# A change to a kernel

A Trainium2 kernel in raw Bass. Each change is traced through the code before it is run; then its result is given, and at the end why.

## The inputs

From the reference program:

~~~python
D_MODEL = 1024
BATCH = 1
SEQ = 2048
DEPTH = 1
CHUNK = 64
EPS = 1e-6
NEG = -1e30
A_HEADS = 8
A_KV_HEADS = 2
A_HEAD_DIM = 64
A_WINDOW = 128
A_WIN_CHUNKS = A_WINDOW // CHUNK
B_HEADS = 8
B_HEAD_DIM = 64
B_KV_RANK = 128
IDX_HEADS = 8
IDX_DIM = 64
TOPK_MAX = 256
Q_BLOCK = 128
REL_BUCKETS = 32
REL_MAX_DIST = 128
N_BIAS_HEADS = A_HEADS + B_HEADS
D_FF = ((-(-8 * D_MODEL // 3)) + 255) // 256 * 256
A_Q_W = A_HEADS * A_HEAD_DIM
A_KV_W = A_KV_HEADS * A_HEAD_DIM
B_Q_W = B_HEADS * B_HEAD_DIM
IDX_Q_W = IDX_HEADS * IDX_DIM
SPLITS = [A_Q_W, A_KV_W, A_KV_W, B_Q_W, B_KV_RANK, IDX_Q_W, IDX_DIM, IDX_HEADS, D_MODEL, D_MODEL]
D_IN = sum(SPLITS)
kernel_name = "hybrid_swa_sink_dsa_gated_trunk"
_drawn_inputs = setup_inputs
def setup_inputs(seed: int = 0) -> dict:
    key = jax.random.key(seed)
    ks = jax.random.split(key, 20)
    f32 = jnp.float32
    def nrm(k, shape, scale):
        return jax.random.normal(k, shape, f32) * scale
    def gain(k, shape):
        return 1.0 + 0.02 * jax.random.normal(k, shape, f32)
    return {
        "x": jax.random.normal(ks[0], (BATCH, SEQ, D_MODEL), f32),
        "norm1_g": gain(ks[1], (DEPTH, D_MODEL)),
        "w_in": nrm(ks[2], (DEPTH, D_MODEL, D_IN), D_MODEL ** -0.5),
        "rel_bias": nrm(ks[3], (REL_BUCKETS, N_BIAS_HEADS), 0.5),
        "sinks": nrm(ks[4], (DEPTH, A_HEADS), 0.5),
        "kv_norm_g": gain(ks[5], (DEPTH, B_KV_RANK)),
        "w_uk": nrm(ks[6], (DEPTH, B_KV_RANK, B_HEAD_DIM), B_KV_RANK ** -0.5),
        "w_uv": nrm(ks[7], (DEPTH, B_KV_RANK, B_HEAD_DIM), B_KV_RANK ** -0.5),
        "w_branch_a": nrm(ks[8], (DEPTH, A_Q_W, D_MODEL), A_Q_W ** -0.5),
        "w_branch_b": nrm(ks[9], (DEPTH, B_Q_W, D_MODEL), B_Q_W ** -0.5),
        "w_out": nrm(ks[10], (DEPTH, D_MODEL, D_MODEL), D_MODEL ** -0.5),
        "norm2_g": gain(ks[11], (DEPTH, D_MODEL)),
        "w_ffn_gate": nrm(ks[12], (DEPTH, D_MODEL, D_FF), D_MODEL ** -0.5),
        "w_ffn_up": nrm(ks[13], (DEPTH, D_MODEL, D_FF), D_MODEL ** -0.5),
        "w_ffn_down": nrm(ks[14], (DEPTH, D_FF, D_MODEL), D_FF ** -0.5),
        "norm_f_g": gain(ks[15], (D_MODEL,)),
    }
def setup_inputs(seed=0):
    import zlib
    import numpy as np
    out = dict(_drawn_inputs(seed))
    spreads = {}
    factors = {'norm1_g': 5.125, 'sinks': 8.0, 'kv_norm_g': 8.0, 'norm2_g': 3.851, 'norm_f_g': 2.862}
    for name, (base, spread) in spreads.items():
        noise = np.random.default_rng([zlib.crc32(name.encode()), seed]).standard_normal(out[name].shape)
        drawn = base * np.exp(spread * noise) if base else spread * noise
        out[name] = __import__('jax').numpy.asarray(drawn.astype(out[name].dtype))
    for name, factor in factors.items():
        out[name] = (out[name] * factor).astype(out[name].dtype)
    return out
~~~

## The kernel

This version passes the check below. Parts that the changes do not touch are left out, as marked.

~~~python
import numpy as np
import concourse.bass as bass
from concourse import mybir
from contextlib import ExitStack
P = 128
ROWS = 512
JT = ROWS // P
HEADS, HD = 8, 64
KVH = 2
NEG = -1e30
EPS = 1e-6
LOWEST = -3e38
# ... lines 13 to 20 left out
    def made(self, sem, key, by=1):
        self.now[sem.name] = self.now.get(sem.name, 0) + by
        self.seen[(sem.name, key)] = self.now[sem.name]
        return by
    def n(self, sem, key):
        return self.known.get((sem.name, key), 1)
def trunk_program(nc, io, known):
# ... lines 28 to 30 left out
    SEQ, D = x.shape[1], x.shape[2]
    DFF = io["w_ffn_gate"].shape[2]
    NB = SEQ // ROWS
    KT = D // P
# ... lines 35 to 40 left out
    n, made = C.n, C.made
    w_in = io["w_in"][0]
    COL = dict(aq=0, ak=512, av=640, bq=768, lat=1280, iq=1408, ikw=1920, gate=1992)
    with ExitStack() as ctx:
        top = (nc.sbuf_base + 63) // 64 * 64
        place = [top]
        def at(name, shape, dt, offset):
            return nc.alloc_sbuf_tensor_at(name, shape, dt, offset=offset)
        def new(name, shape, dt):
            size = int(np.prod(shape[1:])) * (2 if dt == bf16 else 4)
            offset = place[0]
            place[0] += (size + 31) // 32 * 32
            return at(name, shape, dt, offset)
        def region(size):
            offset = place[0]
            place[0] += size
# ... lines 57 to 60 left out
        split_at = place[0]
        WHI = [new(f"WHI{i}", [P, SLOTS, P], f32r) for i in range(2)]
        WLO = [new(f"WLO{i}", [P, SLOTS, P], f32r) for i in range(2)]
        zone = place[0]
# ... lines 65 to 72 left out
        G1, G2 = (new(s, [P, KT], f32) for s in ("G1", "G2"))
# ... lines 74 to 84 left out
        place[0] += (split_at - place[0]) % 512
        rO, r1, rQ, rM, r3 = region(8192), region(32768), region(16384), region(16384), region(32768)
        rX, rK, rT = region(40960), region(16384), region(16384)
        assert place[0] <= nc.sbuf_usable_end, place[0] - nc.sbuf_usable_end
# ... lines 89 to 99 left out
        HThi, HTlo = at("HThi", [P, KT, ROWS], f32r, r3), at("HTlo", [P, KT, ROWS], f32r, r3 + 16384)
# ... lines 101 to 118 left out
        QH = dict(a=at("QA", [P, HEADS, ROWS], f32r, rX), b=at("QB", [P, HEADS, ROWS], f32r, rM))
# ... lines 120 to 148 left out
        H2hi, H2lo = at("H2hi", [P, KT, ROWS], f32r, rQ), at("H2lo", [P, KT, ROWS], f32r, rM)
        GL = at("GL", [P, 2, 2, ROWS], f32, rM)
        M1 = at("M1", [P, 2, ROWS], f32, rM + 8192)
        MGhi, MGlo = at("MGhi", [P, KT, ROWS], f32r, r3), at("MGlo", [P, KT, ROWS], f32r, r3 + 16384)
# ... lines 153 to 155 left out
        def sem(name):
            return ctx.enter_context(nc.semaphore(name))
# ... lines 158 to 164 left out
        bank_full, logits_full, trans_full = sem("bank_full"), sem("logits_full"), sem("trans_full")
        x_in = [sem(f"x_in{j}") for j in range(JT)]
        xr_in = [sem(f"xr_in{j}") for j in range(JT)]
        ss_ready, x_scaled, sq_ready = sem("ss_ready"), sem("x_scaled"), sem("sq_ready")
        var_ready, std_ready, rinv_ready = sem("var_ready"), sem("std_ready"), sem("rinv_ready")
        h_ready, h_hi, h_split = sem("h_ready"), sem("h_hi"), sem("h_split")
        q_hi, q_ready = sem("q_hi"), sem("q_ready")
        k_hi, k_ready, kw_ready, iw_ready = sem("k_hi"), sem("k_ready"), sem("kw_ready"), sem("iw_ready")
        lat_ready, lat_norm, lat_hi, lat_split = sem("lat_ready"), sem("lat_norm"), sem("lat_hi"), sem("lat_split")
        v_hi, v_ready, vat_ready, carried = sem("v_hi"), sem("v_ready"), sem("vat_ready"), sem("carried")
        kat_ready = sem("kat_ready")
        q_out = [sem(f"q_out{i}") for i in range(2)]
        ak_out, va_out, kb_out, vb_out, sc_out = (sem(s) for s in ("ak_out", "va_out", "kb_out", "vb_out", "sc_out"))
        a_in, b_in, sc_in = sem("a_in"), sem("b_in"), sem("sc_in")
        relu_ready, score_added, score_ready = sem("relu_ready"), sem("score_added"), sem("score_ready")
        topk_step, dropped, mask_ready = sem("topk_step"), sem("dropped"), sem("mask_ready")
        threshold_set, tiles_counted = sem("threshold_set"), sem("tiles_counted")
        found_ready, tile_signed, big_set, root_loaded = sem("found_ready"), sem("tile_signed"), sem("big_set"), sem("root_loaded")
        gate_ready = sem("gate_ready")
        gate_out = [sem(f"gate_out{i}") for i in range(2)]
        gate_in = [[sem(f"gate_in{i}{s}") for s in "ab"] for i in range(2)]
        gate_first = [[sem(f"gate_first{i}{s}") for s in "ab"] for i in range(2)]
        masked, negmax, probs, values_done = sem("masked"), sem("negmax"), sem("probs"), sem("values_done")
        x_copied, sink_ready, sums_whole = sem("x_copied"), sem("sink_ready"), sem("sums_whole")
        inverted, fold_set = sem("inverted"), sem("fold_set")
        pt_hi, pt_ready = sem("pt_hi"), sem("pt_ready")
        o_step, o_ready, ot_ready = sem("o_step"), sem("o_ready"), sem("ot_ready")
        sum_out, o_added, o_scaled, o_folded, o_last = (sem(s) for s in ("sum_out", "o_added", "o_scaled", "o_folded", "o_last"))
        sum_in, x_shifted = [sem(f"sum_in{i}") for i in range(2)], [sem(f"x_shifted{i}") for i in range(2)]
        oh_ready, os_ready = sem("oh_ready"), [sem(f"os_ready{s}") for s in range(2)]
        gated, merged, m_hi, m_split = sem("gated"), sem("merged"), sem("m_hi"), sem("m_split")
        silu_ready, ff_ready, ff_hi, ff_split = (sem(s) for s in ("silu_ready", "ff_ready", "ff_hi", "ff_split"))
        rows_added, rows_squared = sem("rows_added"), sem("rows_squared")
        rows_normed = [sem(f"rows_normed{i}") for i in range(2)]
        late_normed = sem("late_normed")
        gf_in, y_ready = sem("gf_in"), sem("y_ready")
        near_in, near_v = sem("near_in"), [sem(f"near_v{i}") for i in range(2)]
        near_scored, near_masked, near_negmax, near_probs = (sem(s) for s in ("near_scored", "near_masked", "near_negmax", "near_probs"))
        near_turned, near_hi, near_ready, near_valued = (sem(s) for s in ("near_turned", "near_hi", "near_ready", "near_valued"))
        near_copied, near_summed, near_inverted = sem("near_copied"), sem("near_summed"), sem("near_inverted")
        near_normed, near_kept = sem("near_normed"), sem("near_kept")
        tabb_in, vb_in, comb_ready = sem("tabb_in"), sem("vb_in"), sem("comb_ready")
        out_done = [sem(f"out_done{j}") for j in range(JT)]
        LOW4 = [t[:, h * ROWS:(h + 1) * ROWS] for t in LP for h in range(2)]
        PLACES = BANK + LOW4
        def bank(key):
            return PLACES[C.known.get(("place", key), 0)]
        def in_tiles(t):
            return t[:, :].rearrange("p (e q) -> p e q", e=4)
        def rows_bank(stage, b, half, j):
            return bank((*stage, b, half, j))
        def rows_job(stage, b, half, q, j):
            return (*stage, b, half, q) if j == JT - 1 else (*stage, b, half, q, j)
        def scores_bank(u, c):
            return bank(("lg", u)) if u[0:2] == (0, "b") else logits((u, c))
        def logits(key):
            return LP[C.known.get(("place", key), 0) // 2 % 2]
        def trans(key):
            return in_tiles(bank(key))
        def weights(w, rows, c0, width=P):
            return w[rows[0] * P:(rows[-1] + 1) * P, c0:c0 + width].rearrange("(k p) c -> p k c", p=P)
        def proj_jobs(b, kind, tiles, width=P):
            return [((kind, b, m), weights(w_in, range(KT), COL[kind] + m * P, width)) for m in range(tiles)]
        def ffn_jobs(b, part):
            jobs = []
            for i in part:
                jobs.append((("fg", b, i), weights(io["w_ffn_gate"][0], range(KT), i * P)))
                jobs.append((("fu", b, i), weights(io["w_ffn_up"][0], range(KT), i * P)))
# ... lines 233 to 236 left out
        def projections(b):
            jobs = proj_jobs(b, "iq", ET) + proj_jobs(b, "ikw", 1, HD + HEADS) + proj_jobs(b, "lat", 1)
            jobs += proj_jobs(b, "av", 1) + proj_jobs(b, "ak", 1) + proj_jobs(b, "aq", ET) + proj_jobs(b, "bq", ET)
            return jobs + proj_jobs(b, "gate", 2 * KT)
        BRANCHES = [(m + i, s) for m in range(0, KT, 2) for s in range(2) for i in range(2)]
        def output_jobs(b):
            jobs = []
            for m in range(0, KT, 2):
                for s, w in enumerate(("w_branch_a", "w_branch_b")):
                    jobs.append((("br", b, m + 1, s), weights(io[w][0], range(ET), m * P, 2 * P)))
            jobs += row_jobs(("wo",), b, io["w_out"][0], range(KT))
# ... lines 248 to 252 left out
        SECOND += [("gate", m) for m in range(2 * KT)]
# ... lines 254 to 269 left out
        PAIRS = JT * HEADS // 2
# ... lines 271 to 284 left out
        def first_at(b, kind, p):
            return all_groups(b).index((kind, p, 0))
        def end_at(b, kind, p):
            return all_groups(b).index(last_group(b, kind, p)[1:])
        def quad_end(b, kind, q):
            return end_at(b, kind, 2 * q + 1)
# ... lines 291 to 299 left out
        def mask_times(b):
            times = [first_at(b, "a", p) - 6 for p in range(PAIRS)] if b == 0 else []
            for p in range(PAIRS):
                steps = 2 * len(chunks_of(pair_heads(b, "b", p)[0][1]))
                for m in range(steps):
                    early = (steps - 1 - m) * len(groups(b, "b", p)) // steps
                    times.append(first_at(b, "b", p) - 4 - (early if p else (steps - 1 - m) * 2 // steps))
            return rising(times)
        def score_times(b):
            times = [first_at(b, "a", p) - 9 for p in range(PAIRS)] if b == 0 else []
            masks, ring, k = mask_times(b)[len(times):], 2 if b else 4, 0
            for p in range(PAIRS):
                for _, u, _ in pair_heads(b, "b", p):
                    for c, w in chunks_of(u):
                        count = len(halves(c, w))
                        for a in range(count):
                            late, soon = masks[k] - (3 if p else 2) - (count - 1 - a), masks[k] - 1
                            times.append(late if k < ring else min(max(late, masks[k - ring]), soon))
                        k += 1
            return rising(times)
        def exp_times(b):
            times = [first_at(b, "a", p) - 4 for p in range(PAIRS)] if b == 0 else []
            for p in range(PAIRS):
                i, count = first_at(b, "b", p), len(groups(b, "b", p))
                times += [i - (4 if count > 3 else 3), i - 2]
                if len(chunks_of(pair_heads(b, "b", p)[0][1])) > 1:
                    times += [i, i + (2 if count > 6 else 1)]
            return rising(times)
        def due(times, i):
            return sum(t == i for t in times)
        LASTQ = PAIRS // 2 - 1
        def sums_at(b, kind, q):
# ... lines 332 to 344 stand in the diff
            return 13 if NEAR_FIRST[q] % 4 == 1 else 12
        def pair_place(b, key):
            if b + 1 == NB or key[0] not in ("fg", "fu"):
                return None, None
            k = [key[2] in part for part in PARTS].index(True)
            return k, 2 * (key[2] - PARTS[k][0]) + (key[0] == "fu")
        def near_values_load(b, key):
            k, place = pair_place(b, key)
            for q in NEAR[k] if k is not None else ():
                if place == max(NEAR_FIRST[q], 0) // 2 + 3:
                    return q
            return None
        def near_load(b, key):
            if b + 1 == NB:
                return None
            if key == ("wo", b, 0, 0):
                return NEAR[0][0]
            for k in range(1, len(PARTS)):
                if key == ("fd", PARTS[k - 1][0], b, 0, 0):
                    return NEAR[k][0]
            k, place = pair_place(b, key)
            for q in NEAR[k][1:] if k is not None else ():
                if place == NEAR_FIRST[q - 1] // 2 + 4:
                    return q
# ... lines 369 to 403 left out
        def _(sp):
# ... lines 405 to 408 left out
            def load_constants():
# ... lines 410 to 413 left out
                for i, (dst, src) in enumerate(consts):
                    made(const_in, i, 16)
                    sp.dma_start(dst, src, allow_slow_non_contiguous=True).then_inc(const_in, 16)
# ... lines 417 to 429 left out
            def spill(key):
                kind, b, m = key
                rows = slice(b * ROWS, (b + 1) * ROWS)
                if kind == "iq" and m == 0 and b + 1 < NB:
                    sp.wait_ge(bank_full, n(bank_full, ("xt", b, KT - 1)))
# ... lines 435 to 455 left out
                if kind == "gate" and m == 2 * KT - 1 and 0 < b < NB - 1:
# ... lines 457 to 485 left out
            def load_scores(b, j):
                w = width_of(b, j)
                made(sc_in, (b, j), 16)
                sp.dma_start(SCD[:, j, 0:w], io["scd"][b, j, :, 0:w]).then_inc(sc_in, 16)
# ... lines 490 to 493 left out
            def load_near(b, q):
                j, g = q // 2, q % 2
                if q:
                    sp.wait_ge(near_scored, n(near_scored, (b, q - 1)))
                elif b > 1:
                    sp.wait_ge(near_scored, n(near_scored, (b - 1, len(NEAR_FIRST) - 1)))
                made(near_in, (b, q), 64)
                keys = slice(b * ROWS + (j - 1) * P, b * ROWS + (j + 1) * P)
                for i in range(2):
                    sp.dma_start(NK[i][:, :].bitcast(f32), io["akd"][i, :, g, keys]).then_inc(near_in, 16)
                    sp.dma_start(NQ[:, 2 * i:2 * i + 2, :].bitcast(f32),
                                 io["qsp"][0, b, 2 * g + i].rearrange("p (s r) -> p s r", s=2)[:, :, j * P:(j + 1) * P]
                                 ).then_inc(near_in, 16)
            def load_near_values(b, q):
                j, g = q // 2, q % 2
                if q > 1:
                    sp.wait_ge(near_valued, n(near_valued, (b, 2 * q - 3)))
                made(near_v[q % 2], (b, q), 16)
                t = b * JT + j
                sp.dma_start(NV[q % 2][:, :, :].bitcast(f32), io["vad"][:, t - 1:t + 1, g * P:(g + 1) * P]).then_inc(near_v[q % 2], 16)
            def load_tables():
                for r in range(2):
                    sp.wait_ge(q_out[r], n(q_out[r], QUERIES[-2 + r]))
                sp.wait_ge(ak_out, n(ak_out, (NB - 1, 1)))
                sp.wait_ge(ftab_out, 256)
                load_table(0, TABA, tab_in, 0)
                load_table(1, TABB, tabb_in, 0)
            def hand_sums(b, q):
                j, g = q // 2, q % 2
                sp.wait_ge(inverted, n(inverted, (b, "b", q)))
                made(sum_out, (b, q), 16)
                sp.dma_start(io["rsd"][b, j, 4 * g:4 * g + 4, :].rearrange("h r -> r h"), RS[:, j, 4 * g:4 * g + 4],
                             allow_slow_non_contiguous=True).then_inc(sum_out, 16)
            def load_sums(b, q):
                j, g = q // 2, q % 2
                sp.wait_ge(sum_out, n(sum_out, (b, q)))
                if q >= 2:
                    sp.wait_ge(o_scaled, n(o_scaled, (b, q - 2)))
                made(sum_in[q % 2], (b, q), 32)
                for s in range(2):
                    sp.dma_start(RR[q % 2][s * HD:(s + 1) * HD, :, :],
                                 io["rsd"][b, j, 4 * g:4 * g + 4, :].rearrange("(e s) r -> s e r", s=2)[s].partition_broadcast(HD)
                                 ).then_inc(sum_in[q % 2], 16)
            def shift_halves(b, q):
                sp.wait_ge(x_copied, n(x_copied, (b, "b", q)))
                if q >= 2:
                    sp.wait_ge(o_scaled, n(o_scaled, (b, q - 2)))
                made(x_shifted[q % 2], (b, q), 64)
                j, g = q // 2, q % 2
                for s in range(2):
                    own, other = (XV[q % 2][i * HD:(i + 1) * HD, :, :].rearrange("d (e s) r -> d e s r", s=2)[:, :, s, :]
                                  for i in (s, 1 - s))
                    r = slice(s * HD, (s + 1) * HD)
                    sp.dma_start(XZ[q % 2][r, :, :], other).then_inc(x_shifted[q % 2], 16)
                    sp.dma_start(OTB[r, 2 * g:2 * g + 2, j * P:(j + 1) * P], own).then_inc(x_shifted[q % 2], 16)
            def first_attention(t):
                if t == 22:
                    load_tables()
                if t == 23:
                    sp.wait_ge(mask_ready, n(mask_ready, (0, JT - 1)))
                    sp.wait_ge(bank_full, n(bank_full, ("iwt", NB - 1)))
                    sp.wait_ge(va_out, n(va_out, NB - 1))
                    for i in range(3):
                        load_window(0, i)
# ... lines 558 to 570 left out
                if t == 31:
                    spill_scores(NB - 1, 2)
                if t == 32:
                    spill_scores(NB - 1, 3)
                    load_queries(0, "b", 0)
                    load_queries(0, "b", 1)
            load_x(0)
            LAG, PROJ = 6, NB * len(projections(0))
            for i, (key, src) in enumerate(JOBS):
                k, width = src.shape[1], src.shape[2]
                if LAG <= i < PROJ:
                    spill(JOBS[i - LAG][0])
                if 10 <= i < 26:
                    write_table(i - 10)
                first_attention(i - PROJ + len(projections(NB - 1)))
                if i >= 2:
                    sp.wait_ge(w_split, i - 1)
                if width > P:
                    raw = WRAW[i % 2][:, :, :].rearrange("p (k s) c -> p k (s c)", k=k)
                else:
                    raw = WRAW[i % 2][:, 0:k, 0:width]
                sp.dma_start(raw, src).then_inc(w_in_sem[i % 2], 16)
                if i == 1:
                    load_constants()
                b = key[2] if key[0] == "fd" else key[1]
                LAST = PARTS[-1][0]
# ... lines 597 to 604 stand in the diff
                        for s in range(2):
# ... lines 606 to 620 stand in the diff
                    q = near_values_load(b, key)
                    if q is not None:
                        if q == 0:
                            sp.wait_ge(bank_full, n(bank_full, ("x2t", b, 1, KT // 2 - 1)))
                        load_near_values(b + 1, q)
                    if key == ("fu", b, FT - 1):
                        sp.wait_ge(near_valued, n(near_valued, (b + 1, PAIRS - 1)))
                        load_table(1, TABB, tabb_in, b + 1)
                    if key == ("fd", LAST, b, 0, 2):
                        sp.wait_ge(bank_full, n(bank_full, ("fu", b, FT - 1)))
                        load_keys(b + 1, 0)
                        load_keys(b + 1, 1)
                    if key in (("fd", LAST, b, 1, 0), ("fd", LAST, b, 1, 1)):
                        load_queries(b + 1, "b", key[4])
                    if key == ("fd", LAST, b, 1, 2):
                        sp.wait_ge(mask_ready, n(mask_ready, (b + 1, JT - 1)))
                        load_keys(b + 1, 2)
                if key == ("fg", b, LAST + 2):
                    sp.wait_ge(bank_full, n(bank_full, rows_job(("fd", PARTS[-2][0]), b, 1, len(PARTS[-2]) // 2 - 1, JT - 1)))
                    made(gf_in, b, 16)
                    sp.dma_start(GFB[:, :], io["norm_f_g"].partition_broadcast(P)).then_inc(gf_in, 16)
                if key == ("fd", LAST, NB - 1, 1, len(PARTS[-1]) // 2 - 1):
                    for j in range(JT):
                        sp.wait_ge(y_ready, n(y_ready, (NB - 1, j)))
# ... lines 645 to 649 left out
        def _(pool):
            def attend(b, first_job):
# ... lines 652 to 691 left out
                def fold(q):
# ... lines 693 to 695 left out
                    nc.gpsimd.tensor_tensor(XZ[s][:, :, :], XZ[s][:, :, :], o, ALU.add).then_inc(o_added, made(o_added, (b, q)))
                    pool.wait_ge(o_added, n(o_added, (b, q)))
                    pool.wait_ge(sum_in[s], n(sum_in[s], (b, q)))
                    nc.gpsimd.tensor_tensor(o, XZ[s][:, :, :], RR[s][:, :, :], ALU.mult).then_inc(o_scaled, made(o_scaled, (b, q)))
# ... lines 700 to 712 left out
                    pool.wait_ge(taba_ready, HEADS)
                else:
                    pool.wait_ge(near_scored, n(near_scored, (b, PAIRS // 2 - 1)))
                pool.wait_ge(tabb_in, n(tabb_in, b))
                pool.wait_ge(mask_ready, n(mask_ready, (b, JT - 1)))
                if b == 0:
                    pool.wait_ge(ident_in, 16)
                    nc.gpsimd.tensor_tensor(FOLD[:, :], IDENT[:, 0:HD], IDENT[:, HD:P], ALU.add).then_inc(fold_set, 1)
                for i in range(FIRST, len(all_groups(b)) + AFTER):
                    for kind, q in quads(b):
                        if i == (sums_at(b, kind, q) - 1 if b else quad_end(b, kind, q)):
                            whole_sums(kind, q)
                    for u in range(PAIRS // 2):
                        if b == 0 and i == first_at(b, "a", 2 * u + 1) - 6:
                            add_sink(u)
                            lower_near(u)
                    while combined[0] < PAIRS and combine_times[combined[0]] <= i:
                        combine(2 * combined[0])
                        combine(2 * combined[0] + 1)
                        combined[0] += 1
                    while lowered[0] < len(lower_times) and lower_times[lowered[0]] <= i:
                        lower(lowered[0])
                        lowered[0] += 1
                        if lowered[0] == len(lower_times):
# ... lines 737 to 743 stand in the diff
            def split(i):
                src = JOBS[i][1]
                k, width = (src.shape[1], src.shape[2]) if src.shape[2] <= P else (SLOTS, P)
                raw = WRAW[i % 2][:, 0:k, 0:width]
                hi, lo = WHI[i % 2][:, 0:k, 0:width], WLO[i % 2][:, 0:k, 0:width]
                pool.wait_ge(w_in_sem[i % 2], 16 * (i // 2 + 1))
                if i >= 2:
                    pool.wait_ge(bank_full, n(bank_full, JOBS[i - 2][0]))
                nc.gpsimd.tensor_scalar(hi, raw, 1.0, 1.0, ALU.mult, ALU.mult).then_inc(w_hi, 1)
                pool.wait_ge(w_hi, i + 1)
                nc.gpsimd.tensor_tensor(lo, raw, hi.bitcast(f32), ALU.subtract).then_inc(w_split, 1)
            def near_norm(b, q):
                j, hs = q // 2, slice(4 * (q % 2), 4 * (q % 2) + 4)
                pool.wait_ge(near_inverted, n(near_inverted, (b, q)))
                nc.gpsimd.tensor_tensor(NLG[q % 2][:, :, :], NLG[q % 2][:, :, :], RS[:, j, hs].unsqueeze(2).to_broadcast([P, 4, BAND]),
                                        ALU.mult).then_inc(near_normed, made(near_normed, (b, q)))
            def scale_late(b):
                for j in (2, 3):
                    pool.wait_ge(rinv_ready, n(rinv_ready, (b, 1, j)))
                    nc.gpsimd.tensor_scalar(XH[:, j, :], X1[:, j, :], SS[:, j:j + 1], 1.0, ALU.mult, ALU.mult
                                            ).then_inc(late_normed, made(late_normed, (b, j)))
            for i, (key, _) in enumerate(JOBS):
                if key[0] == "br" and key[2:] == (1, 0):
                    attend(key[1], i)
                if key[0] == "fu" and key[2] == 0:
                    scale_late(key[1])
                if key[0] != "br" or key[2] > 1:
# ... lines 771 to 781 stand in the diff
            job_no = [0]
            def take(kind, sem_, key, use):
                places = rings[kind][taken[kind] % len(rings[kind])]
                taken[kind] += 1
                for done, what in [owner[i] for i in places[0:1] + tuple(i for i in places[1:] if owner.get(i) != owner.get(places[0]))
                                   if i in owner]:
                    pe.wait_ge(done, n(done, what))
                for i in places:
                    owner[i] = (sem_, key)
                C.seen[("place", use)] = places[0]
                return PLACES[places[0]] if len(places) == 1 else LP[places[0] // 2 % 2]
            def three(dst, whi, wlo, mhi, mlo, first, last):
                nc.tensor.matmul(dst, whi, mhi, start=first, stop=False)
                nc.tensor.matmul(dst, whi, mlo, start=False, stop=False)
                return nc.tensor.matmul(dst, wlo, mhi, start=False, stop=last)
            def job(mhi, mlo, release, ready=None, todo=None, owed=0, beside=None, ring="bank"):
                i = job_no[0]
                key, src = JOBS[i]
                job_no[0] += 1
                k, width = src.shape[1], src.shape[2]
                dst = take(ring, *release, key)[0:width, :]
                pe.wait_ge(w_split, i + 1)
                for s in range(k):
                    if ready is not None:
                        pe.wait_ge(ready[0], n(ready[0], (*ready[1], s)))
# ... lines 807 to 813 left out
            def branch(b, m, s, beside=None):
# ... lines 815 to 817 left out
                for c in range(2):
                    dst = take("bank" if m or s else "low", *((m_split, (b, m + c)) if s else (gated, (b, m + c, s))),
                               ("br", b, m + c, s))
# ... lines 821 to 829 left out
                    last.then_inc(bank_full, made(bank_full, ("br", b, m + c, s)))
            def rows(stage, b, shi, slo, part, ready, beside=iter(()), between=None):
                for half in range(D // ROWS):
                    dst = [take("bank" if half else "low", rows_added, (b, stage, half, j), (*stage, b, half, j)) for j in range(JT)]
                    count = len(part) // 2 - (2 if half and between else 0)
                    for q in range(count):
# ... lines 836 to 851 left out
                    if count < len(part) // 2:
                        i = job_no[0]
                        job_no[0] += 2
                        for q, j in [(count, 0), (count, 1), (count + 1, 0), (count + 1, 1),
                                     (count, 2), (count, 3), (count + 1, 2), (count + 1, 3)]:
                            if j == 0:
                                pe.wait_ge(w_split, i + 1 + q - count)
                            w, r = (i + q - count) % 2, slice(j * P, (j + 1) * P)
# ... lines 860 to 864 left out
                            if q > count or j == JT - 1:
                                last.then_inc(bank_full, made(bank_full, rows_job(stage, b, half, q, j)))
                            if (q, j) == (count, JT - 1):
# ... lines 868 to 878 left out
            for s in range(2):
                dst = take("bank", ftab_ready, s, ("ft", s))
# ... lines 881 to 895 left out
            def project(b):
# ... lines 897 to 920 left out
                for s, (kind, m) in enumerate(SECOND):
# ... lines 922 to 929 left out
                    if s == 0:
# ... lines 931 to 934 left out
                        dst = take("bank", iw_ready, b, ("iwt", b))
# ... lines 936 to 939 left out
                    if s == 1:
                        pe.wait_ge(vat_ready, n(vat_ready, b))
                        dst = take("bank", v_ready, (b, "va", 0), ("va", b))
# ... lines 943 to 945 left out
                    if s == KVSLOT:
                        pe.wait_ge(lat_split, n(lat_split, b))
                        pe.wait_ge(wu_ready, 2)
                        dst = take("bank", k_ready, (b, "kb", 0), ("kb", b))
                        three(dst[:, :], WUKhi[:, :], WUKlo[:, :], LThi[:, :], LTlo[:, :], True, True
                              ).then_inc(bank_full, made(bank_full, ("kb", b)))
                        dst = take("bank", v_ready, (b, "vb", 0), ("vb", b))
# ... lines 953 to 956 left out
            def attend(b):
# ... lines 958 to 987 left out
                def transposes(kind, p, g):
                    grp = groups(b, kind, p)[g]
                    dst = in_tiles(take("trans", pt_ready, (b, kind, p, g), (b, kind, p, g)))
# ... lines 991 to 999 left out
                def values(kind, p, g):
                    key = (b, kind, p, g)
                    tiles, first = key_tiles(b, kind, p // 4)
                    if g == 0 and p % 2 == 0:
                        kept = (o_folded, b) if b and p // 2 == LASTQ else (x_copied, (b, kind, p // 2))
                        values.bank = take("values", *kept, ("v", b, kind, p // 2))
                        if kind == "b" and p == 0:
                            pe.wait_ge(vb_in, n(vb_in, b))
                    dst = values.bank[:, p % 2 * 2 * P:(p % 2 + 1) * 2 * P]
# ... lines 1009 to 1017 left out
                def turn_back(kind, q):
                    dst = take("trans", o_ready, (b, kind, q), ("x", b, kind, q))
# ... lines 1020 to 1024 left out
                def out_transposes(kind, j):
                    dst = in_tiles(take("trans", ot_ready, (b, kind, j), ("on", b, kind, j)))
# ... lines 1027 to 1039 left out
                for i in range(-2, len(seq)):
# ... lines 1041 to 1044 left out
                    if i >= 0:
                        values(*seq[i])
                    for kind, q in quads(b) if b == 0 else ():
                        if i == quad_end(b, kind, q) + 1:
                            turn_back(kind, q)
                        if q % 2 and i == quad_end(b, kind, q) + 5:
# ... lines 1051 to 1057 left out
            def near(b, part_no, h):
                for q in NEAR[part_no] if b < NB else ():
                    j, g, since = q // 2, q % 2, h - NEAR_FIRST[q]
# ... lines 1061 to 1068 left out
                    _, turn, value, turn_next = near_after(q)
                    for p, turn_after, value_after in ((2 * q, turn, value), (2 * q + 1, turn_next, near_last(q))):
# ... lines 1071 to 1078 left out
                        if since == value_after:
                            if p % 2 == 0:
                                near.bank = take("near_values", near_kept, (b, q), ("near v", b, q))
                                pe.wait_ge(near_v[q % 2], n(near_v[q % 2], (b, q)))
                            dst = near.bank[:, p % 2 * 2 * P:(p % 2 + 1) * 2 * P]
# ... lines 1084 to 1094 left out
            for b in range(NB):
                for _ in ahead[0] if b else attend(b):
                    pass
                for m in range(0, KT, 2):
# ... lines 1099 to 1101 left out
                def turn(t):
                    dst = [take("low", h_split, (b, 1, t, p), ("x2t", b, t, p)) for p in range(KT // 2)]
                    for j in (2 * t, 2 * t + 1):
                        for k in range(KT):
# ... lines 1106 to 1113 left out
                def first_gate():
# ... lines 1115 to 1117 left out
                    dst = take("pair", silu_ready, (b, 0), key)
                    pe.wait_ge(w_split, i + 1)
                    for t, s in [(0, s) for s in range(KT)] + [(1, s) for s in range(KT)]:
                        if (t, s) == (0, KT - 2):
# ... lines 1122 to 1130 left out
                        last = nc.tensor.matmul(dst[:, r], WLO[i % 2][:, s, :], hi, start=False, stop=(s == KT - 1),
                                                skip_group_check=True)
                    last.then_inc(bank_full, made(bank_full, key))
                rows(("wo",), b, MGhi, MGlo, range(KT), m_split, between=lambda: turn(0))
                for part_no, part in enumerate(PARTS):
                    near(b + 1, part_no, -1)
                    for i in part:
# ... lines 1138 to 1145 left out
                        else:
                            job(H2hi, H2lo, (silu_ready, (b, i)), beside=beside, ring="pair")
                        job(H2hi, H2lo, (ff_split, (b, i)), beside=beside_up, ring="pair")
# ... lines 1149 to 1154 left out
        def _(act):
            SCALE = HD ** -0.5
            def full(key):
                act.wait_ge(bank_full, n(bank_full, key))
                return bank(key)
# ... lines 1160 to 1177 left out
            for dst, src in consts:
                act.dma_start(dst, src, allow_slow_non_contiguous=True).then_inc(const_first, 16)
# ... lines 1180 to 1215 left out
            def attend(b):
# ... lines 1217 to 1246 left out
                def x_copy(kind, q):
                    act.wait_ge(values_done, n(values_done, last_group(b, kind, 2 * q + 1)))
                    if b and q >= 2:
                        act.wait_ge(o_added, n(o_added, (b, q - 2)))
                    elif b == 0 and quads(b).index((kind, q)) >= 2:
                        act.wait_ge(trans_full, n(trans_full, ("x", b) + quads(b)[quads(b).index((kind, q)) - 2]))
                    if b and q == LASTQ:
# ... lines 1254 to 1258 left out
                def out_copy(kind, j):
                    ot = OTA if kind == "a" else OTB
                    act.wait_ge(trans_full, n(trans_full, ("on", b, kind, j)))
                    nc.scalar.copy(ot[:, :, j * P:(j + 1) * P], trans(("on", b, kind, j))[:, :, :]
# ... lines 1263 to 1266 left out
                for i in range(FIRST, len(seq) + AFTER):
                    if i == 0:
                        yield
                    if 0 <= i < len(seq):
# ... lines 1271 to 1275 left out
                        nc.scalar.copy(PThi[r][:, 0:w, :], trans(key)[:, 0:w, :]).then_inc(pt_hi, made(pt_hi, key))
                    for q in range(1, PAIRS // 2, 2) if b == 0 else ():
                        for kind in kinds(b):
                            if i == quad_end(b, kind, q) + 8:
                                out_copy(kind, q // 2)
                    for kind, q in quads(b):
                        if i == quad_end(b, kind, q) + 2:
# ... lines 1283 to 1289 left out
            def load_gate(b, m, s):
                act.wait_ge(gated, n(gated, (b, m - 2, s)))
                act.dma_start(GL[:, m % 2, s, :], io["gates"][b, s * KT + m]).then_inc(gate_in[m % 2][s], 16)
# ... lines 1293 to 1297 left out
            def near(b, part_no, h):
                for q in NEAR[part_no] if b < NB else ():
                    j, g, since = q // 2, q % 2, h - NEAR_FIRST[q]
                    if since == near_after(q)[0]:
# ... lines 1302 to 1308 left out
                    for p, after in ((2 * q, near_after(q)[1]), (2 * q + 1, near_after(q)[3])):
                        if since == after:
# ... lines 1311 to 1313 left out
                            nc.scalar.copy(NPhi[p % 2][:, :, :], in_tiles(bank(("near t", b, p)))).then_inc(near_hi, made(near_hi, (b, p)))
                for q in NEAR[part_no] if b < NB else ():
                    if h - NEAR_FIRST[q] == near_last(q):
# ... lines 1317 to 1319 left out
                        nc.scalar.copy(NLV[0:HD, :, :], in_tiles(bank(("near v", b, q)))[HD:P, :, :]
# ... lines 1321 to 1362 left out
            def project(b):
# ... lines 1364 to 1366 left out
                for k in range(KT):
                    act.wait_ge(bank_full, n(bank_full, ("xt", b, k)))
                    bk = bank(("xt", b, k))
# ... lines 1370 to 1388 left out
                for s, (kind, m) in enumerate(SECOND):
# ... lines 1390 to 1408 left out
                    elif kind == "gate":
                        bk = full(("gate", b, m))
                        g = b * KT + m // 2
# ... lines 1412 to 1443 left out
            for b in range(NB):
                if b == 0:
                    for r in range(2):
                        act.wait_ge(gate_out[r], 16 * NB * KT)
# ... lines 1448 to 1456 left out
                for e in range(ET):
                    if b and e == 0:
                        act.wait_ge(o_scaled, n(o_scaled, (b, LASTQ - 1)))
                    if b and e == 2:
                        act.wait_ge(o_last, n(o_last, b))
# ... lines 1462 to 1464 left out
                for m in range(KT):
# ... lines 1466 to 1471 left out
                    nc.scalar.copy(MGhi[:, m, :], bank(("br", b, m, 1))[:, :]).then_inc(m_hi, made(m_hi, (b, m)))
                    if m + 2 < KT:
                        load_gate(b, m + 2, 0)
                        load_gate(b, m + 2, 1)
                act.wait_ge(bank_full, n(bank_full, ("br", b, KT - 1, 1)))
# ... lines 1477 to 1508 left out
                for t in range(2):
# ... lines 1510 to 1516 left out
                    for p in range(KT // 2):
                        act.wait_ge(bank_full, n(bank_full, ("x2t", b, t, p)))
                        bk = bank(("x2t", b, t, p))
# ... lines 1520 to 1522 left out
                for part_no, part in enumerate(PARTS):
                    for i in part:
# ... lines 1525 to 1532 left out
                        nc.scalar.copy(FFhi[:, i - part[0], :], bank(("fu", b, i))[:, :]).then_inc(ff_hi, made(ff_hi, (b, i)))
# ... lines 1534 to 1556 left out
        def _(dve):
            SCALE = HD ** -0.5
            def full(key):
                dve.wait_ge(bank_full, n(bank_full, key))
                return bank(key)
# ... lines 1562 to 1594 left out
            def search(b):
# ... lines 1596 to 1605 left out
                def count(some, threshold, op):
# ... lines 1607 to 1614 left out
                dve.wait_ge(topk_step, count(own, lambda j: 0.0, ALU.is_ge))
                if len(js) > 2:
                    yield
                dve.wait_ge(topk_step, count(others, lambda j: 0.0, ALU.is_ge))
# ... lines 1619 to 1625 left out
                for it in range(STEPS):
                    bit = 2 ** (STEPS - 1 - it)
                    dve.wait_ge(threshold_set, first_step[b] + it + 1)
                    at_count = count(own, lambda j: THR[:, j:j + 1].bitcast(f32), ALU.is_ge)
# ... lines 1630 to 1647 left out
                dve.wait_ge(topk_step, count(others, lambda j: THR[:, j:j + 1].bitcast(f32), ALU.is_gt))
# ... lines 1649 to 1676 left out
            def attend(b):
# ... lines 1678 to 1722 left out
                def scale_heads(kind, q):
# ... lines 1724 to 1729 left out
                    x = trans(("x", b, kind, q)).rearrange("p e q -> p (e q)")[:, 0:4 * HD].rearrange("p (h d) -> p h d", h=4)
# ... lines 1731 to 1738 left out
                def fold_last():
                    s, rows = LASTQ % 2, slice((JT - 1) * P, JT * P)
                    dve.wait_ge(x_copied, n(x_copied, (b, "b", LASTQ)))
# ... lines 1742 to 1745 left out
                    last.then_inc(o_folded, made(o_folded, b))
                    dve.wait_ge(o_folded, n(o_folded, b))
                    dve.wait_ge(sum_in[s], n(sum_in[s], (b, LASTQ)))
                    nc.vector.tensor_tensor(OTB[:, 2:4, rows], OTB[:, 2:4, rows], RR[s][:, :, :], ALU.mult
                                            ).then_inc(o_last, made(o_last, b))
# ... lines 1751 to 1756 left out
                for i in range(FIRST, len(seq) + AFTER):
                    if i == -2:
                        yield
                    if 0 <= i < len(seq):
# ... lines 1761 to 1763 left out
                        nc.vector.tensor_tensor(PTlo[r][:, 0:w, :], trans(key)[:, 0:w, :], PThi[r][:, 0:w, :].bitcast(f32),
# ... lines 1765 to 1767 left out
                    for kind, q in quads(b):
                        if i == sums_at(b, kind, q):
                            invert(kind, q)
                        if b == 0 and i == quad_end(b, kind, q) + 3:
# ... lines 1772 to 1776 left out
            def near(b, part_no, h):
                for q in NEAR[part_no] if b < NB else ():
                    j, g, since = q // 2, q % 2, h - NEAR_FIRST[q]
# ... lines 1780 to 1793 left out
                    for p, after in ((2 * q, near_after(q)[1]), (2 * q + 1, near_after(q)[3])):
                        if since == after:
                            dve.wait_ge(near_hi, n(near_hi, (b, p)))
                            nc.vector.tensor_tensor(NPlo[p % 2][:, :, :], in_tiles(bank(("near t", b, p))),
                                                    NPhi[p % 2][:, :, :].bitcast(f32), ALU.subtract
                                                    ).then_inc(near_ready, made(near_ready, (b, p)))
                    if since == near_sums(q):
# ... lines 1801 to 1805 left out
                    if since == near_last(q) + 1:
                        dve.wait_ge(near_copied, n(near_copied, (b, q)))
                        x = bank(("near v", b, q))[0:HD, :].rearrange("d (e s r) -> d e s r", e=2, s=2)
# ... lines 1809 to 1838 left out
            def project(b):
                for k in range(KT):
                    bk = bank(("xt", b, k))
# ... lines 1842 to 1931 left out
            for b in range(NB):
# ... lines 1933 to 1951 left out
                for m, s in BRANCHES:
# ... lines 1953 to 1956 left out
                    dve.wait_ge(bank_full, n(bank_full, ("br", b, m, s)))
                    bk = bank(("br", b, m, s))
# ... lines 1959 to 1989 left out
                for j in range(JT):
                    add_row(("wo",), None, 0, KT // 2 - 1, j)
# ... lines 1992 to 1998 left out
                def lower_half(t, p):
                    r = slice(2 * t * P, 2 * (t + 1) * P)
                    dve.wait_ge(h_hi, n(h_hi, (b, 1, t, p)))
                    bk = bank(("x2t", b, t, p))
# ... lines 2003 to 2006 left out
                for j in range(2):
                    add_row(("wo",), None, 1, KT // 2 - 1, j)
# ... lines 2009 to 2012 left out
                add_row(("wo",), None, 1, KT // 2 - 1, 2)
                lower_half(0, 2)
                add_row(("wo",), None, 1, KT // 2 - 1, 3)
# ... lines 2016 to 2018 left out
                for p in range(KT // 2):
# ... lines 2020 to 2108 left out
~~~

## The check

Each version is built for the chip and then run in the instruction-level simulator with its race detector on. The run must end, and the outputs must be finite and agree with the reference within bounds. A version can fail by a data race, a semaphore race, a deadlock, NaN or inf, wrong values, a read of memory that it has not written, or a refusal by the build. The simulator fills memory that was never written with NaN and refuses most reads of bytes that still belong to an earlier tile.

## Change 1, to the kernel above

~~~diff
--- before.py
+++ after.py
@@ -332,13 +332,13 @@
             if b == 0:
                 return quad_end(b, kind, q) + 2
             count = len(groups(b, kind, 2 * q + 1))
-            return first_at(b, kind, 2 * q + 1) + (4 if count > 6 else 3 if count > 4 else 1)
+            return first_at(b, kind, 2 * q + 1) + (3 if count > 6 else 2 if count > 4 else 0)
         FIRST = -9
         AFTER = 10
         NEAR = [(0, 1, 2), (3, 4, 5), (6, 7)]
         NEAR_FIRST = (1, 7, 13, -1, 5, 11, -1, 5)
         def near_after(q):
-            return (2, 6, 9, 8) if NEAR_FIRST[q] % 4 == 1 else (3, 7, 10, 9)
+            return (2, 7, 9, 8) if NEAR_FIRST[q] % 4 == 1 else (3, 7, 10, 9)
         def near_sums(q):
             return 3 if NEAR_FIRST[q] % 4 == 1 else 5
         def near_last(q):
@@ -597,8 +597,9 @@
                 if key == ("br", b, 1, 1):
                     for q in range(LASTQ - 1) if b else ():
                         hand_sums(b, q)
-                        load_sums(b, q)
                         shift_halves(b, q)
+                        if q < LASTQ - 2:
+                            load_sums(b, q)
                     last = units(b, "b")[-1]
                     sp.wait_ge(masked, n(masked, (last, chunks_of(last)[-1][0])))
                     for m in range(2):
@@ -606,15 +607,16 @@
                             made(gate_first[m][s], b, 16)
                             sp.dma_start(GL[:, m, s, :], io["gates"][b, s * KT + m]).then_inc(gate_first[m][s], 16)
                     if b:
+                        load_sums(b, LASTQ - 2)
                         hand_sums(b, LASTQ - 1)
-                        load_sums(b, LASTQ - 1)
                         shift_halves(b, LASTQ - 1)
                         hand_sums(b, LASTQ)
+                        load_sums(b, LASTQ - 1)
                         load_sums(b, LASTQ)
                 if b + 1 < NB:
-                    if key[0] == "br" and key[3] and key[2] < KT:
+                    if key[0] == "br" and (key[3] == 0 and key[2] > 1 or key[2:] == (KT - 1, 1)):
                         sp.wait_ge(bank_full, n(bank_full, ("br", b, 0, 0)))
-                        load_scores(b + 1, key[2] // 2)
+                        load_scores(b + 1, key[2] // 2 - 1 + key[3])
                     q = near_load(b, key)
                     if q is not None:
                         load_near(b + 1, q)
@@ -737,7 +739,7 @@
                             split(first_job)
                             split(first_job + 1)
                     for q in range(LASTQ) if b else ():
-                        if i == quad_end(b, "b", q) + 5:
+                        if i == min(quad_end(b, "b", q) + 9, quad_end(b, "b", LASTQ) + 4):
                             fold(q)
                     if 0 <= i - end_at(b, "b", free) - 2 < ET:
                         split_low(i - end_at(b, "b", free) - 2)
@@ -771,11 +773,11 @@
                     split(i)
                 k, place = pair_place(key[1], key)
                 for q in NEAR[k] if k is not None else ():
-                    if place == (NEAR_FIRST[q] + near_after(q)[1]) // 2:
+                    if place == (NEAR_FIRST[q] + near_sums(q) + 2) // 2:
                         near_norm(key[1] + 1, q)
         @block.tensor
         def _(pe):
-            rings = dict(bank=[(0,), (1,), (2,), (3,)], pair=[(0,), (1,), (2,)], values=[(0,)], trans=[(1,), (2,), (3,)],
+            rings = dict(bank=[(0,), (1,), (2,), (3,)], pair=[(0,), (1,), (2,), (3,)], values=[(0,)], trans=[(1,), (2,), (3,)],
                          low=[(4,), (5,), (6,), (7,)], logits=[(4, 5), (6, 7)], near_scores=[(4, 5)], near_turn=[(6,)],
                          near_values=[(7,)])
             taken, owner = {kind: 0 for kind in rings}, {}
~~~

### Trace

1. The diff in order.
   - `sums_at` for b > 0 is one step earlier (3/2/0 in place of 4/3/1). It drives Pool `whole_sums`, DVE `invert`, and RS.
   - `near_after` becomes (2,7,9,8), so the first turn of some near quads is one slot later (bank 6, NPhi/NPlo).
   - In the SP `br` block, `shift_halves` comes before `load_sums`. `load_sums` runs in the loop only for `q < LASTQ - 2`, and the remaining loads come later (`sum_in`, RR, `sum_out`, `o_scaled`).
   - `load_scores` hangs on other `br` keys (SCD, `sc_in`).
   - Pool `fold(q)` moves from `quad_end + 5` to `min(quad_end + 9, quad_end(LASTQ) + 4)`.
   - `near_norm` has a new place formula.
   - Ring `pair` gains bank 3.

2. Numbers. JT = 4 and HEADS = 8, so PAIRS = 16 and LASTQ = 7. NB = 4. The quads of b > 0 are 0..7, and quad q holds pairs 2q and 2q+1. Row block j = 3 (pairs 12 to 15) covers 4b+4 key tiles. With four slots to a transposed bank and two heads a pair, the count is 4, 6, 8 groups for b = 1, 2, 3. This agrees with the thresholds `count > 4` and `count > 6`.

3. `sums_at`. Can the sums be asked for before the exps are issued? For count 8, `exp_times` gives i-4, i-2, i, i+2. Pool's `whole_sums` is at first+2 and `invert` at first+3. For count 6 the last exp is at first+1, Pool at first+1, invert at first+2. For count 4 there is one chunk, the last exp is at first-2, Pool at first-1. The last masks are at first-4. The earlier step therefore follows or coincides with the work it needs, and ACT's exp does not depend on a later Pool sum. The waits inside `whole_sums` and `invert` are left out.

4. `near_after`. With NEAR_FIRST 1, 13, 5, 5 the turns are at since 7 and 8, the values at 9 and 13. Bank 6 is a one-entry ring; the take for pair 2q+1 waits for the earlier owner, and DVE increments `near_ready` at since 7. For NEAR_FIRST = 1 the first turn is h = 8 and the value is h = 10. Order holds.

5. `near_norm` place. Old `(1+6)//2 = 3`, new `(1+3+2)//2 = 3`; 13 gives 9 and 9; 5 gives 5 and 5. For the other kind, 7 gives 7 and 7, -1 gives 3 and 3, 11 gives 9 and 9. Nothing moves.

6. Ring `pair`. Can bank 3 be overwritten early? `take` waits on `owner[i]` whichever ring owned it, and readers find the bank through `("place", use)`. Inside a part, fg i+2 now reuses fg i's bank and waits on `silu_ready` of i, not `ff_split` of i. ACT's copy of FFhi for i stands in an earlier trip of the same queue than silu i+2; its wait is left out. No fault is visible. With 44 jobs a block, the ring starts at bank 0 each time.

7. `load_scores`. Keys pass `br` with m+1 = 3, 5, 7 and s = 0, giving 0, 1, 2; then (7, 1) gives 7//2 - 1 + 1 = 3. The four j are each loaded once. BRANCH jobs load only odd m, so no key repeats.

8. The SP order for b = 3, key `("br", b, 1, 1)`. `range(LASTQ - 1)` is 0..5. `hand_sums` and `shift_halves` run for all six; `q < LASTQ - 2` is q < 5, so `load_sums(b, 5)` is not issued there. SP then executes `sp.wait_ge(masked, n(masked, (last, chunks_of(last)[-1][0])))`, issues gate loads, and only then `load_sums(b, LASTQ - 2)`, which is q = 5.

9. Who needs that load? `fold(5)` on Pool contains `pool.wait_ge(sum_in[s], n(sum_in[s], (b, q)))` with s = 1. `sum_in[1]` is raised by q = 1, 3, 5, 7 in that order, each by 32, so the fold needs the load of q = 5 itself. Does the fold stand after the point where SP is freed?

10. Let E = `quad_end(3, "b", 5)`. Pairs 12 to 15 have 8 groups each: first_at is E+1, E+9, E+17, E+25, and `quad_end(7)` is E+32. `fold(5)` is at min(E+9, E+36) = E+9. The last mask of pair 15 is at first_at - 4 = E+21 by `mask_times` (m = 3, early = 0). The Pool queue is thus stopped at E+9 until DVE has issued its step E+21.

11. Can DVE reach E+21 with Pool stopped at E+9? `whole_sums` for quad 6 is on Pool at `sums_at - 1`: first_at(13) = E+9, plus 3, minus 1 = E+11. Pool has not issued it. DVE runs `invert` of quad 6 at `sums_at` = E+12, before its mask at E+21. With 2048 keys there are two chunks, which Pool adds, and `sums_whole` is the semaphore for that. `invert`'s wait line is left out, but RS is not whole without it. Any `combine` or `lower` due on Pool after E+9 for pairs 14 and 15 would be held in the same way.

12. The loop closes: Pool at E+9 waits for `sum_in[1]` of q 5; SP waits for `masked` of the last unit; DVE at E+12 waits for Pool's E+11. The Trainium skill's PSUM page calls the VectorE and GpSimdE queues strict FIFO, so neither passes its stopped wait.

13. Did the old text have this? `load_sums(5)` stood before the masked wait. Only `fold(6)` stood behind it, at quad_end(6)+5 = E+21, the step of the last mask itself, and Pool's sums of quad 7 came later. Its margin was exactly zero but not negative. For b = 1 the new fold is at E+9 with the mask at E+9. For b = 2 the mask is at E+15, while `whole_sums(6)` is at E+8, already done; that block depends on the unseen combine times.

14. `x_copy(7)` needs `o_added` of 5, which comes before the `sum_in` wait, so that link is safe. `shift_halves(6)` waits `o_scaled` of 4, whose load is in the loop.

15. Weighing: races, wrong operands and banks show no fault. The cycle among Pool, SP and DVE over `fold(5)` is fixed by program order at b = 3 at the latest, resting only on `invert` waiting for Pool's sum. The forecast is a deadlock.

Verdict before the run: it deadlocks (chance of passing: 13 in 100).

### Result

The version failed with a semaphore race.

~~~text
SemaphoreRace: SP (I-1024) waits for semaphore $200 sum_out >= 112, which can be met by SP (I-1014) (incremented it to 112) and also by SP (I-1022) (incremented it to 128): on hardware the wait may pass after either.
~~~

## Trying a fix

`hand_sums` adds 16 to `sum_out` per quad, so in block 1 quad 6 brings 112 and quad 7 brings 128. The change put `hand_sums(b, LASTQ)` before `load_sums(b, LASTQ - 1)`, whose wait is for 112. The transfer of quad 7 is then in flight before that wait and is ordered neither after it nor after the transfer of quad 6, so its engines' increments can fill the count. A repair has to put the wait of quad 6 before the transfer of quad 7. A second semaphore would also separate them, but the swap needs none. The other displaced load, that of quad 5, has no such race, yet steps 8 to 12 likely show a deadlock behind `masked`; it returns to the loop, after `shift_halves`.

~~~diff
--- before.py
+++ after.py
@@ -599,6 +599,5 @@
                         hand_sums(b, q)
                         shift_halves(b, q)
-                        if q < LASTQ - 2:
-                            load_sums(b, q)
+                        load_sums(b, q)
                     last = units(b, "b")[-1]
                     sp.wait_ge(masked, n(masked, (last, chunks_of(last)[-1][0])))
@@ -608,9 +607,8 @@
                             sp.dma_start(GL[:, m, s, :], io["gates"][b, s * KT + m]).then_inc(gate_first[m][s], 16)
                     if b:
-                        load_sums(b, LASTQ - 2)
                         hand_sums(b, LASTQ - 1)
                         shift_halves(b, LASTQ - 1)
+                        load_sums(b, LASTQ - 1)
                         hand_sums(b, LASTQ)
-                        load_sums(b, LASTQ - 1)
                         load_sums(b, LASTQ)
                 if b + 1 < NB:
~~~

Every `sum_out` wait now precedes the next `hand_sums`. In the loop, `load_sums(5)` adds only the wait for its own transfer, since `shift_halves(5)` already waits for `o_scaled` of 3. `fold(5)` no longer needs `masked`, and `fold(6)` no longer needs the inversion of quad 7. What remains is a fault in parts left untouched: the turns at 7 and 8 sharing bank 6, or the fourth `pair` bank. A pass is more likely than not. Chance of passing: 77 in 100.

The patched version passed the check.

The run confirms that the patched version passes; it was not run on a chip. Putting the wait of quad 6 before the transfer of quad 7 cures the race. That transfer no longer overlaps the wait, and the load of quad 5 is no longer deferred past `masked`. Returning that load to the loop is not needed against the reported race and was not run apart from the swap; the deadlock it guards against rests on left-out lines. "A repair has to put" is too strong: the next sentence names another cure.

## Why change 1 failed

The deciding rule is in the Trainium skill's DMA page as well as the message: two DMAs in flight on one semaphore can satisfy a wait before the earlier has landed. An increment that the wait does not count is safe if it is ordered after that wait, or after the increments that the wait counts.

Before the change, `load_sums(b, LASTQ - 1)` stood before `hand_sums(b, LASTQ)`, so its wait passed before the transfer of quad 7 was issued. Without that order a chip could read stale `rsd` into `RR` (not run).

The trace in hindsight. What step 8 says is true, but it stops early. It traced the `br` block up to `load_sums(b, LASTQ - 2)` and never went on through the tail. Step 9 counted only `sum_in`; no step counted `sum_out`, although step 1 listed it. Step 15's claim that races "show no fault" is false: the race stands in that tail.

`made(sum_out, (b, q), 16)` and `sp.wait_ge(sum_out, n(sum_out, (b, q)))` were printed. Writing 96, 112, 128 beside the tail shows the wait for 112 after the spill that reaches 128.

The deadlock of steps 8 to 12 was not observed: the check stopped at the race, likely in b = 1, while the trace put the cycle at b = 3. Its arithmetic holds if each of pairs 12 to 15 has 8 groups, which left-out lines decide, but step 15's "resting only on `invert` waiting for Pool's sum" says too much: the lines that raise `masked` are left out as well as `invert`'s wait.

The tail likely held a second cycle at b = 3. `fold(6)` at E+25 needs a load that stood behind `hand_sums(b, LASTQ)`, which waits for the `invert` of quad 7 at E+28, after Pool's `whole_sums` at E+27. The patched version has neither: it loads q = 5 before the `masked` wait and q = 6 before the spill of q = 7, and `fold(6)` comes after the last mask at E+21.

To carry over. When a change moves a DMA's completion wait past the issue of a later DMA, list the increments of every semaphore involved in the new queue order. If a wait's target is below the total already issued on that semaphore by DMAs, and the increments beyond the target are not ordered after those that it counts, it does not prove that the earlier transfer landed.
